# A change to a kernel

A Trainium2 kernel in raw Bass. Each change is traced through the code before it is run; then its result is given, and at the end why.

## The inputs

From the reference program:

~~~python
D_MODEL = 1024
BATCH = 1
SEQ = 1024
DEPTH = 1
DEC_BATCH = 8
DEC_SEQ = 4
PAST_LEN = 1024
PAGE_SIZE = 128
PLE_DIM = 256
GROUP_W = D_MODEL // 4
CONV_W = 3
POOL_WINDOWS = (2, 4, 8, 16)
POOL_GW = GROUP_W // len(POOL_WINDOWS)
POOL_BUF = max(POOL_WINDOWS) - 1
DSA_HEADS = 4
DSA_HD = GROUP_W // DSA_HEADS
IDX_HEADS = 8
IDX_HD = 64
IDX_SCALE = IDX_HEADS ** -0.5 * IDX_HD ** -0.5
TOPK_MAX = 256
DIFF_HEADS = 4
DIFF_VD = GROUP_W // DIFF_HEADS
DIFF_QD = DIFF_VD // 2
D_FF = 2816
Q_BLOCK = 128
EPS = 1e-6
SPLIT_SIZES = (GROUP_W, GROUP_W, GROUP_W,
               GROUP_W,
               DSA_HEADS * DSA_HD, DSA_HD, DSA_HD,
               IDX_HEADS * IDX_HD, IDX_HEADS, IDX_HD,
               DIFF_HEADS * 2 * DIFF_QD, DIFF_HEADS * 2 * DIFF_QD, DIFF_HEADS * DIFF_VD)
D_IN = sum(SPLIT_SIZES)
kernel_name = 'hymba_style_hybrid_decode_step'
~~~

The reference program's inputs, by name, type and shape:

~~~text
x_prompt: float32 [1, 1024, 1024]
x_sample: float32 [8, 4, 1024]
state_conv_a: float32 [1, 8, 2, 256]
state_pool: float32 [1, 8, 15, 256]
state_ffn: float32 [1, 8, 2, 2816]
cache_c_k: float32 [80, 1, 128, 64]
cache_c_v: float32 [80, 1, 128, 64]
cache_c_idx: float32 [80, 1, 128, 64]
cache_d_k: float32 [80, 1, 128, 4, 64]
cache_d_v: float32 [80, 1, 128, 4, 64]
page_table: int32 [8, 8]
p_prompt: float32 [1, 1, 1024, 256]
p_sample: float32 [1, 8, 4, 256]
norm_mix: float32 [1, 1024]
w_in: float32 [1, 1024, 2760]
conv_a: float32 [1, 3, 256]
pool_maps: float32 [1, 4, 64, 64]
pool_scale: float32 [1, 256]
diff_lambda: float32 [1, 4, 32]
diff_subln: float32 [1, 64]
w_out: float32 [1, 1024, 1024]
norm_ffn: float32 [1, 1024]
w_gate: float32 [1, 1024, 2816]
w_up: float32 [1, 1024, 2816]
conv_ffn: float32 [1, 3, 2816]
w_down: float32 [1, 2816, 1024]
norm_ple: float32 [1, 1024]
w_ple_gate: float32 [1, 1024, 1024]
w_ple: float32 [1, 256, 1024]
norm_final: float32 [1024]
~~~

## The kernel

This version passes the check below. Parts that the changes do not touch are left out, as marked.

~~~python
import math
from contextlib import ExitStack
import numpy as np
import concourse.bass as bass
from concourse import mybir
P = 128
D = 1024
KC = D // P
SEQ, DB, DT = 1024, 8, 4
NS = DB * DT
NT = SEQ + NS
TC = NT // 3
QT = SEQ // P
PAST, PAGE = 1024, 128
NPG = PAST // PAGE
NK = PAST + NS
# ... lines 17 to 19 left out
TOPK = 256
HD = 64
# ... lines 22 to 27 left out
BIG = 1e30
GB, GC, GH, PV = 0, 2, 4, 6
KA, KB, QI, CQ, DK, DQ, CV, DV = 8, 9, 10, 14, 16, 18, 20, 21
# ... lines 31 to 37 left out
TILES = list(range(TOPK // P, QT))
SC_AT = {i: sum((j + 1) * P for j in TILES if j < i) for i in TILES}
# ... lines 40 to 45 stand in the diff
def layout(pieces):
    at, out = 0, {}
    for name, n in pieces:
        out[name] = (at, n)
        at += n
# ... lines 51 to 62 stand in the diff
            return ctx.enter_context(nc.sbuf_tensor(name, shape, dt))
        def sem(name):
            return ctx.enter_context(nc.semaphore(name))
        arena_at = (nc.sbuf_base + 31) // 32 * 32
        arena = sb("arena", [P, 2 * KC * NT])
# ... lines 68 to 70 left out
        def carve(n):
            taken[0] += n
            assert taken[0] <= 2 * KC * NT
            return arena[:, taken[0] - n:taken[0]]
        vtok = carve((QT + 1) * 384).rearrange("p (t f) -> p t f", f=384)
        SC = carve(SC_N)
        YF = carve(SC_N)
        YY = YF.bitcast(u16)
        y_hi, y_lo = YY[:, 0:SC_N], YY[:, SC_N:2 * SC_N]
        kring = carve(2 * NPG * PAGE).rearrange("p (s g c) -> p s g c", s=2, c=PAGE)
# ... lines 81 to 87 stand in the diff
        cf = carve(4)
        rs4 = carve(20)
        lamw = carve(4)
        CP = carve(P)
        newcp = carve(NS)
# ... lines 93 to 99 left out
        pages = sb("pages", [P, 3 * 2 * KC * P])
# ... lines 101 to 107 left out
        TN = sb("TN", [P, 3, NT])
        small = sb("small", [P, 40])
        ps = [ctx.enter_context(nc.psum_tensor(f"ps{j}", [P, 4, 512], f32)) for j in range(2)]
        def c_(name, rows=P):
            at, n = CONST[name]
            return cst[0:rows, at:at + n]
# ... lines 114 to 116 left out
        class Chain:
            def __init__(self, eng, name):
                self.eng, self.sem, self.n = eng, sem(name), 0
            def link(self, ins):
# ... lines 121 to 126 stand in the diff
        ones_set = sem("ones_set")
        w_raw = [sem("w_raw0"), sem("w_raw1")]
# ... lines 129 to 135 left out
        def split_lo(dve, n, slot):
            dve.wait_ge(w_hi, n + 1)
            nc.vector.tensor_tensor(wl[:, slot], wr[:, slot], wh[:, slot].bitcast(f32), ALU.subtract).then_inc(w_lo, 1)
# ... lines 139 to 144 left out
        class Norm:
            def __init__(self, name, src, gain, split=True):
                self.src, self.gain, self.split = src, p_(gain), split
                self.sq, self.sum, self.stat = sem(name + "_squares"), sem(name + "_sums"), sem(name + "_stat")
# ... lines 149 to 151 left out
            def act(self, act, ready):
                for k in range(KC):
                    ready(act, k)
                    if k >= 3:
                        act.wait_ge(self.sum, k - 2)
                    dst = TN[:, 0] if k == 0 else TN[:, 1 + k % 2]
                    nc.scalar.activation(dst, self.src(k), ACT.Square).then_inc(self.sq, 1)
# ... lines 159 to 162 left out
                if self.split:
                    for k in range(KC):
                        act.wait_ge(self.xn, k + 1)
                        nc.scalar.activation(xh[:, k], TN[:, 1 + k % 2], ACT.Copy).then_inc(self.hi, 1)
            def dve(self, dve):
                for k in range(1, KC):
                    dve.wait_ge(self.sq, k + 1)
                    if k > 1:
                        dve.wait_ge(self.sum, k - 1)
                    nc.vector.tensor_tensor(TN[:, 0], TN[:, 0], TN[:, 1 + k % 2], ALU.add).then_inc(self.sum, 1)
# ... lines 173 to 178 left out
                for k in range(KC):
# ... lines 180 to 183 left out
                    if self.split:
                        dve.wait_ge(self.hi, k + 1)
                        nc.vector.tensor_tensor(xl[:, k], TN[:, 1 + k % 2], xh[:, k].bitcast(f32),
                                                ALU.subtract).then_inc(self.lo, 1)
# ... lines 188 to 195 left out
            def pe(self, pe):
                pe.wait_ge(self.sum, KC - 1)
# ... lines 198 to 221 left out
            last.then_inc(w_used, 1)
        relu = TN[:, 0:2]
# ... lines 224 to 233 stand in the diff
        idx_mm, idx_relu, idx_acc = sem("idx_product"), sem("idx_relu"), sem("idx_sum")
        d_mixed, maps_mm, maps_cp = sem("pool_input"), sem("pool_mapped"), sem("pool_copied")
        lam_sum, lam_exp = sem("lambda_sums"), sem("lambda_exps")
        IDX = [(i, h) for i in TILES for h in range(IDXH)]
        def causal(i):
            return CM[:, SEQ - (i + 1) * P:SEQ]
        def scores(j):
            if j < len(TILES):
                i = TILES[j]
                return SC_AT[i], (i + 1) * P, P
            return SC_S, NK, NS
# ... lines 245 to 252 stand in the diff
        def maps_of(n):
            return 1 if ITEMS[n][0] == "dsa" else 2
        def unit(n, m=0):
            return sum(maps_of(a) for a in range(n)) + m
        def tile_no(n):
            return sum(ITEMS[a][0] in PROMPT for a in range(n)) // 4
        def sample_no(n):
            return sum(ITEMS[a][0] not in PROMPT for a in range(n))
        def ends_tile(n):
            return ITEMS[n][0] in PROMPT and ITEMS[n][2] == 3
# ... lines 263 to 265 left out
        exp_done = sem("exponentials")
# ... lines 267 to 273 left out
        yt_ready = sem("tile_output")
        o_tr = sem("tile_transposed")
        o_cp = sem("tile_stored")
        def flat(pair, rows=slice(0, P)):
# ... lines 278 to 287 left out
        def pe_idx(pe):
            for u, (i, h) in enumerate(IDX):
                if u >= 2:
                    pe.wait_ge(idx_relu, u - 1)
                half = slice(HD * (h % 2), HD * (h % 2) + HD)
                keys = KA if h % 2 else KB
                S = (i + 1) * P
# ... lines 295 to 308 left out
        def pe_logits(pe, n):
            kind, i, h = ITEMS[n]
            for m in range(maps_of(n)):
# ... lines 312 to 315 left out
                if kind in PROMPT:
                    S = (i + 1) * P
                    if kind == "diff":
                        r = HD * (h % 2) + 32 * m
                        part, q, k = slice(r, r + 32), DQ + h // 2, DK + h // 2
                    else:
                        part, q, k = slice(HD * (h % 2), HD * (h % 2) + HD), CQ + h // 2, KB if h % 2 else KA
# ... lines 323 to 347 left out
        def pe_outputs(pe, n):
            kind, i, h = ITEMS[n]
            pe.wait_ge(p_cp, n + 1)
            pt = PT[:, n % 2]
            if kind in PROMPT:
                if h == 0 and tile_no(n) >= 2:
                    pe.wait_ge(o_cp, tile_no(n) - 1)
                v = P + HD * h if kind == "diff" else 0
                for b in range(i + 1):
                    last = nc.tensor.matmul(bank(6 + tile_no(n) % 2)[:, h * HD:(h + 1) * HD], pt[:, b * P:(b + 1) * P],
                                            vtok[:, b, v:v + HD], start=b == 0, stop=b == i)
            else:
                for c in range(2):
                    for g in range(NPG + 1):
                        rows = P if g < NPG else NS
                        if kind == "sdiff":
                            v = diff_pages(i, g // 4)[:, g % 4, 256 + c * P:256 + (c + 1) * P] if g < NPG else vtok[0:NS, QT, P + c * P:P + (c + 1) * P]
# ... lines 365 to 370 left out
        def pe_transposes(pe, n):
            kind, i, h = ITEMS[n]
# ... lines 373 to 386 left out
        def pe_item(pe, n):
# ... lines 388 to 393 left out
            if 0 <= n - 4 < NI and ends_tile(n - 4):
                tile = tile_no(n - 4)
                pe.wait_ge(yt_ready, tile + 1)
# ... lines 397 to 404 left out
        def act_idx(act):
            for u, (i, h) in enumerate(IDX):
                S = (i + 1) * P
                act.wait_ge(idx_mm, u + 1)
                if u >= 2:
                    act.wait_ge(idx_acc, u - 1)
                nc.scalar.activation(relu[:, u % 2, 0:S], flat(u % 2)[:, 0:S], ACT.Relu, scale=IDX_SCALE).then_inc(idx_relu, 1)
# ... lines 412 to 424 left out
        def act_item(act, n):
            if 0 <= n - 2 < NI and ITEMS[n - 2][0] not in PROMPT:
                kind, i, h = ITEMS[n - 2]
# ... lines 428 to 430 left out
                else:
                    o = bank(5)[0:HD, 0:32].rearrange("p (b h t) -> p h b t", b=2, h=4)
                    for h in range(4):
                        half = slice(HD * (h % 2), HD * (h % 2) + HD)
                        last = nc.scalar.activation(samples(Z[half, GH + h // 2])[:, 2 * i:2 * i + 2], o[:, h], ACT.Copy)
                last.then_inc(so_cp, 1)
            if n < NI:
                kind, i, h = ITEMS[n]
                act.wait_ge(neg_max, n + 1)
                prompt = kind in PROMPT
                rows, S = (P, (i + 1) * P) if prompt else (32, NK)
                for m in range(maps_of(n) if prompt else 1):
                    col = 2 * (n % 2) + m
                    p = Pb[0:rows, n % 2, m, 0:S]
                    last = nc.scalar.activation(p, p, ACT.Exp, bias=nm[0:rows, col:col + 1], scale=SCALE[kind], accum_out=sm[0:rows, col:col + 1])
                last.then_inc(exp_done, 1)
            if 0 <= n - 1 < NI:
                kind, i, h = ITEMS[n - 1]
# ... lines 449 to 455 left out
                        last = nc.scalar.activation(pt[:, b * P:b * P + w], bank(4 + b // 4)[:, 0:w], ACT.Copy)
                else:
# ... lines 458 to 463 stand in the diff
                act.wait_ge(o_tr, tile + 1)
                for j in range(2):
                    src = bank(6 + tile % 2)[:, 256 + j * P:256 + (j + 1) * P]
                    dst = Z[:, (PV if kind == "diff" else GH) + j, i * P:(i + 1) * P]
# ... lines 468 to 474 stand in the diff
                if u:
                    dve.wait_ge(idx_acc, u)
# ... lines 477 to 482 stand in the diff
            Us, Ts = (a[:, 2 + SEQ:n].rearrange("p (b t) -> p b t", t=6) for a in (U, T))
            st = p_("st_conv").rearrange("p (c b t) -> p c b t", c=2, t=2)[:, c]
            w = p_("conv_a")[:, 3 * c:3 * c + 3]
            tok = lambda slot: Z[:, slot, SEQ:NT].rearrange("p (b t) -> p b t", t=DT)
# ... lines 487 to 533 left out
        def dve_lambda(dve, link):
# ... lines 535 to 537 left out
            nc.vector.tensor_tensor_reduce(out=small[:, 0:32], in0=lp[:, 64:96], in1=lp[:, 96:128], scale=1.0, scalar=0.0,
                                           op0=ALU.mult, op1=ALU.add, accum_out=lamw[:, 1:2]).then_inc(lam_sum, 1)
            dve.wait_ge(lam_exp, 1)
            link(nc.vector.tensor_tensor(small[:, 32:33], lamw[:, 3:4], lamw[:, 2:3], ALU.subtract))
# ... lines 542 to 621 stand in the diff
            if n >= 2:
                dve.wait_ge(p_tr, n - 1)
            for m in range(maps_of(n)):
                u = unit(n, m)
                dve.wait_ge(qk_mm, u + 1)
                src, top = flat(u % 2), mx[:, c + m:c + m + 1]
                if kind in PROMPT:
                    S = (i + 1) * P
                    mask = causal(i) if kind == "diff" or i not in TILES else SC[:, SC_AT[i]:SC_AT[i] + S]
                    last = nc.vector.tensor_tensor_reduce(out=Pb[:, n % 2, m, 0:S], in0=src[:, 0:S], in1=mask, scale=1.0,
                                                          scalar=-3e38, op0=ALU.add, op1=ALU.max, accum_out=top)
                elif m == 1 and kind == "sdiff":
                    last = nc.vector.tensor_tensor_reduce(out=Pb[0:32, n % 2, 0, PAST:NK], in0=src[0:32, 0:NS],
                                                          in1=c_("dmask", NS)[:, i * NS:(i + 1) * NS], scale=1.0,
                                                          scalar=-3e38, op0=ALU.add, op1=ALU.max, accum_out=top[0:32])
                else:
                    at, w = (PAST, NS) if m else (0, PAST)
                    last = nc.vector.tensor_scalar(Pb[0:32, n % 2, 0, at:at + w], src[0:32, 0:w], 0.0, -3e38, ALU.add, ALU.max,
                                                   accum_out=top[0:32])
                last.then_inc(row_max, 1)
            dve.wait_ge(row_max, unit(n) + maps_of(n))
            k = maps_of(n)
            if kind not in PROMPT:
                link(nc.vector.tensor_tensor(mx[0:32, c:c + 1], mx[0:32, c:c + 1], mx[0:32, c + 1:c + 2], ALU.max))
# ... lines 646 to 670 stand in the diff
            dve.wait_ge(pv_mm, n + 1)
            if tile >= 1:
# ... lines 673 to 680 stand in the diff
                dve.wait_ge(head_rstd, tile + 1)
# ... lines 682 to 697 stand in the diff
        ka_new, dk_new = ex[:, 768:800], ex[:, 800:864].rearrange("p (c t) -> p c t", c=2)
# ... lines 699 to 702 left out
        def diff_pages(b, half):
            at = (b % 2) * NPG * 512 + half * 2048
            x = pages[:, at:at + 2048] if at < 6144 else kflat[:, 0:2048]
            return x.rearrange("p (g c) -> p g c", c=512)
        def dsa_pages(j, b):
            at = ((j % 2) * 2 + b) * NPG * 192
# ... lines 709 to 715 stand in the diff
        pt_in = sem("page_table_loaded")
        zeroed, copied, wcol_mm, wsel_set = sem("sample_zeroed"), sem("sample_copied"), sem("wcol_product"), sem("wsel_set")
        sidx_mm, sidx_relu, sscore_mm, sscored = sem("sidx_product"), sem("sidx_relu"), sem("sscore_product"), sem("sample_scored")
        dsq, dsum_mm, dmean, drstd, dy = sem("dhead_squares"), sem("dhead_sums"), sem("dhead_means"), sem("dhead_rstd"), sem("dhead_out")
        COLS = [(0, 512), (512, 512), (1024, NS)]
        def load_page(sp, dst, src_of, no, done):
            page = sp.value_load(ptab[0:1, bass.ds(no, 1)], min_val=0, max_val=d["c_pages"].shape[0] - 1)
            sp.dma_start(dst, src_of(bass.ds(page, 1))).then_inc(done, 16)
        def sp_idx_pages(sp):
            sp.wait_ge(pt_in, 16)
            sp.wait_ge(w_used, NZ)
            for b in range(DB):
                if b >= 2:
                    sp.wait_ge(sidx_mm, b - 1)
# ... lines 730 to 732 left out
        def item_no(kind, i):
            return ITEMS.index((kind, i, 0))
        def sp_diff_pages(sp):
# ... lines 736 to 741 stand in the diff
                    load_page(sp, diff_page(b, g), lambda i: d["d_pages"][i].rearrange("o p c -> p (o c)"), b * NPG + g, d_in[b % 2])
        def sp_dsa_pages(sp):
            sp.wait_ge(pv_mm, item_no("sdiff", DB - 1) + 1)
            for j in range(DB // 2):
                if j >= 2:
                    sp.wait_ge(pv_mm, item_no("sdsa", j - 2) + 1)
# ... lines 748 to 751 left out
        def act_sample_copies(act):
            act.wait_ge(zeroed, 1)
            act.wait_ge(outs_stored, 16 * 7)
            for h in range(IDXH):
                half = slice(HD * (h % 2), HD * (h % 2) + HD)
                last = nc.scalar.activation(qis[HD:P, :, h], samples(Z[half, QI + h // 2]), ACT.Copy)
            last.then_inc(copied, 1)
            for h in range(4):
                half = slice(HD * (h % 2), HD * (h % 2) + HD)
# ... lines 761 to 764 left out
            for c in range(2):
                for r in range(4):
                    part = slice(32 * r, 32 * r + 32)
# ... lines 768 to 771 left out
            nc.scalar.activation(dk_new, Z[:, DK:DK + 2, SEQ:NT], ACT.Copy).then_inc(copied, 1)
# ... lines 773 to 776 left out
        def dve_wsel(dve, link):
            dve.wait_ge(wcol_mm, 1)
            for g in range(2):
                link(nc.vector.tensor_tensor_reduce(out=small[:, 20:28], in0=bank(7)[:, 8 * g:8 * g + 8], in1=c_("hsel"), scale=1.0,
                                                    scalar=0.0, op0=ALU.mult, op1=ALU.add, accum_out=wcol[:, g:g + 1]))
                nc.vector.tensor_scalar(wsel[:, g], c_(f"sel{g}"), wcol[:, g:g + 1], None, ALU.mult).then_inc(wsel_set, 1)
        def pe_sidx(pe, b):
            pe.wait_ge(k_in[b % 2], 16 * NPG * (b // 2 + 1))
            if b == 0:
                pe.wait_ge(copied, 1)
                pe.wait_ge(maps_cp, 2)
                pe.wait_ge(v_cp, QT + 1)
# ... lines 789 to 808 left out
        def dve_sscore(dve):
            dve.wait_ge(sscore_mm, 1)
            for j, (a, w) in enumerate(COLS[:2]):
                nc.vector.tensor_copy(SC[0:NS, SC_S + a:SC_S + a + w], bank(j)[0:NS, 0:w])
            nc.vector.tensor_tensor(SC[0:NS, SC_S + PAST:SC_N], bank(2)[0:NS, 0:NS], c_("newmask", NS), ALU.add).then_inc(sscored, 1)
        TAIL = FIRST_DSA + 4
        def act_sdiff_tail(act):
            act.wait_ge(dsum_mm, 1)
            nc.scalar.activation(omean, bank(5)[:, 0:64], ACT.Identity, bias=eps[:, :], scale=1.0 / HD).then_inc(dmean, 1)
        def dve_sdiff_sum(dve, link):
            dve.wait_ge(so_cp, DB)
            O = so.rearrange("p b (c r) -> p c b r", c=2)
            o = od.rearrange("p (c b t) -> p c b t", c=2, t=DT)
            for h in range(4):
                c, half = h // 2, slice(HD * (h % 2), HD * (h % 2) + HD)
                last = nc.vector.tensor_tensor(o[half, c], O[half, c, :, 8 * h:8 * h + 4], O[half, c, :, 8 * h + 4:8 * h + 8], ALU.add)
            link(last)
            nc.vector.tensor_tensor(osqs, od, od, ALU.mult).then_inc(dsq, 1)
        def dve_sdiff_out(dve):
            dve.wait_ge(drstd, 1)
            for c in range(2):
                nc.vector.scalar_tensor_tensor(Z[:, PV + c, SEQ:NT], od[:, 32 * c:32 * c + 32], subln[:, :],
                                               orstd[:, 32 * c:32 * c + 32], ALU.mult, ALU.mult).then_inc(dy, 1)
        def pool_sdiff_tail(pool):
            pool.wait_ge(dmean, 1)
            nc.gpsimd.tensor_tensor(orstd, omean, neghalf[:, 0:1].to_broadcast([P, 64]), ALU.pow).then_inc(drstd, 1)
        def pe_sdiff_tail(pe):
            pe.wait_ge(dsq, 1)
            nc.tensor.matmul(bank(5)[:, 0:64], c_("headones"), osqs, start=True, stop=True).then_inc(dsum_mm, 1)
        H = Z[:, 8:16]
# ... lines 839 to 871 left out
        def act_mixers(act):
            act.wait_ge(dy, 2)
            act.wait_ge(so_cp, sample_no(NI))
            act.wait_ge(o_cp, 2 * QT)
            for k in range(KC):
                nc.scalar.activation(xh[:, k], Z[:, k], ACT.Copy).then_inc(y_hi_cp, 1)
        def dve_mixers(dve):
            for k in range(KC):
                dve.wait_ge(y_hi_cp, k + 1)
                nc.vector.tensor_tensor(xl[:, k], Z[:, k], xh[:, k].bitcast(f32), ALU.subtract).then_inc(y_lo_cp, 1)
        def pool_reload(pool):
            pool.wait_ge(pv_mm, NI)
            for k in range(KC):
                pool.dma_start(H[:, k], d["xT"][k]).then_inc(x_again[k], 16)
        def pe_out(pe):
            pe.wait_ge(y_lo_cp, KC)
            for m in range(KC):
                n = W_OUT + m
                pe.wait_ge(w_lo, n + 1)
# ... lines 891 to 900 stand in the diff
        def act_out(act):
# ... lines 902 to 906 left out
        def dve_out(dve):
            for m in range(KC):
                dve.wait_ge(w_used, W_OUT + m + 1)
                dve.wait_ge(x_again[m], 16)
                nc.vector.tensor_tensor(by_bank(H[:, m]), by_bank(H[:, m]), ps[(W_OUT + m) % 2][:, 0:3, 0:TC], ALU.add).then_inc(h_out, 1)
# ... lines 912 to 919 left out
        def pe_gate_up(pe, g):
            for f in (2 * g, 2 * g + 1):
# ... lines 922 to 925 left out
                block_product(n).then_inc(w_used, 1)
# ... lines 927 to 929 left out
                block_product(n + 1).then_inc(w_used, 1)
# ... lines 931 to 997 left out
        def dve_down(dve, g):
            for m in range(KC):
                for c in range(3):
# ... lines 1001 to 1004 left out
                    cols = H[:, m, c * TC:(c + 1) * TC]
# ... lines 1006 to 1108 left out
        def _(pool):
# ... lines 1110 to 1119 left out
            for dst, src in outs:
                pool.dma_start(dst, src).then_inc(outs_stored, 16)
            for tile in range(QT):
                pool.wait_ge(ss_ready, tile + 1)
                nc.gpsimd.tensor_tensor(rs4[:, 16:20], rs4[:, 12:16], neghalf[:, 0:4], ALU.pow).then_inc(head_rstd, 1)
# ... lines 1125 to 1179 left out
        def _(dve):
# ... lines 1181 to 1185 left out
            for n in range(2):
                split_lo(dve, n, n)
# ... lines 1188 to 1194 stand in the diff
                    dve_conv(dve, link, n - 13)
                if n in (15, 17):
                    dve_pool(dve, link, (n - 15) // 2)
            dve.wait_ge(outs_stored, 16 * 7)
            dve.wait_ge(v_cp, QT + 1)
            nc.vector.memset(ex[:, 0:768], 0.0).then_inc(zeroed, 1)
            dve.wait_ge(masks_set, 2)
            nc.vector.tensor_scalar(CP, CM[:, SEQ - P:SEQ], BIG, None, ALU.add)
# ... lines 1203 to 1214 stand in the diff
                    dve_sdiff_out(dve)
            dve_mixers(dve)
            for n in (W_OUT, W_OUT + 1):
                split_lo(dve, n, n % 2)
# ... lines 1219 to 1233 left out
        def _(pe):
# ... lines 1235 to 1247 left out
            pe.wait_ge(v_cp, QT + 1)
# ... lines 1249 to 1291 left out
def constants():
    c = np.zeros((P, CONST_N), np.float32)
    def put(name, a):
        at, n = CONST[name]
        c[0:a.shape[0], at:at + n] = a
# ... lines 1297 to 1314 left out
    put("inv_w", 1.0 / win)
    cnt = np.minimum(win[:, :, None], np.arange(1, 17)[None, None])
    put("inv_cnt", (1.0 / cnt).reshape(P, 32))
    valid = np.stack([i * P + row + 1 for i in TILES] + [PAST + row % DT + 1], 1)
# ... lines 1319 to 1324 stand in the diff
    def put(name, a):
        at, n = PARAM[name]
        p[0:a.shape[0], at:at + n] = a.reshape(a.shape[0], n)
    put("g_mix", i["norm_mix"][0].reshape(KC, P).T)
# ... lines 1329 to 1334 left out
    put("subln", np.tile(i["diff_subln"][0], 2)[:, None])
# ... lines 1336 to 1395 left out
~~~

## The check

Each version is built for the chip and then run in the instruction-level simulator with its race detector on. The run must end, and the outputs must be finite and agree with the reference within bounds. A version can fail by a data race, a semaphore race, a deadlock, NaN or inf, wrong values, a read of memory that it has not written, or a refusal by the build. The simulator fills memory that was never written with NaN and refuses most reads of bytes that still belong to an earlier tile.

## Change 1, to the kernel above

~~~diff
--- before.py
+++ after.py
@@ -40,6 +40,8 @@
 SC_S = sum((j + 1) * P for j in TILES)
 SC_N = SC_S + NK
 NTOP = len(TILES) + 1
+ACT_TOP = [NTOP - 2, NTOP - 3, NTOP - 4]
+DVE_TOP = [NTOP - 1, 0, 2, 1]
 NW = NZ + KC + 3 * FC + 2 + KC
 OUTS = {"y": (KC, P, NT), "st_mix": (P, 2, 1 + DB, 17), "st_ffn": (P, FC, 1 + DB, 2), "c_k": (HD, NT), "c_v": (HD, NT),
         "c_idx": (HD, NT), "d_k": (2, P, NT), "d_v": (2, P, NT)}
@@ -51,12 +53,13 @@
     return out, at
 CONST, CONST_N = layout([("ident", P), ("hsel", 8), ("sel0", 32), ("sel1", 32), ("e0", P), ("e1", P),
                          ("rep", P), ("newmask", NS), ("dmask", DB * NS), ("lam_a", 1), ("lam_b", 1),
-                         ("inv_w", 2), ("inv_cnt", 32), ("headones", P), ("kneg", NTOP), ("kdiff", NTOP)])
+                         ("inv_w", 2), ("inv_cnt", 32), ("headones", P), ("kneg", NTOP), ("kdiff", NTOP), ("kmul", NTOP), ("kadd", NTOP)])
 PARAM, PARAM_N = layout([("g_mix", KC), ("g_ffn", KC), ("g_ple", KC), ("g_final", KC), ("conv_a", 6),
                          ("pool_scale", 2), ("conv_ffn", FC * 3), ("subln", 1), ("lam", P),
                          ("maps", 2 * P), ("st_conv", 2 * DB * 2), ("st_pool", 2 * DB * 15)])
 def build(nc, d):
-    f32, f32r, i32, u16 = mybir.dt.float32, mybir.dt.float32r, mybir.dt.int32, mybir.dt.uint16
+    f32, f32r, i32 = mybir.dt.float32, mybir.dt.float32r, mybir.dt.int32
+    u16, bf16 = mybir.dt.uint16, mybir.dt.bfloat16
     ALU, ACT, AX = mybir.AluOpType, mybir.ActivationFunctionType, mybir.AxisListType
     with ExitStack() as ctx:
         def sb(name, shape, dt=f32):
@@ -81,7 +84,7 @@
         qis = carve(IDXH * NS).rearrange("p (b h t) -> p b h t", b=DB, h=IDXH)
         wsel = carve(2 * NS).rearrange("p (g t) -> p g t", g=2)
         wcol = carve(2)
-        tk = carve(12 * NTOP).rearrange("p (a j) -> p a j", j=NTOP)
+        tk = carve(13 * NTOP).rearrange("p (a j) -> p a j", j=NTOP)
         mx = carve(4)
         nm = carve(4)
         sm = carve(4)
@@ -121,6 +124,12 @@
                 self.n += 1
                 ins.then_inc(self.sem, 1)
                 self.eng.wait_ge(self.sem, self.n)
+            def mark(self, ins):
+                self.n += 1
+                ins.then_inc(self.sem, 1)
+                return self.n
+            def until(self, mark):
+                self.eng.wait_ge(self.sem, mark)
         s_const = sem("constants_loaded")
         outs_stored = sem("outputs_stored")
         x_loaded = [sem(f"x_loaded{k}") for k in range(KC)]
@@ -224,10 +233,11 @@
         CM = TN[:, 2, 0:SEQ]
         Pb = Z[:, QI:QI + 4].rearrange("p (a b) t -> p a b t", a=2)
         PT = Z[:, CV:CV + 2]
-        junk = [TN[:, 0, a * NT // 2:(a + 1) * NT // 2].bitcast(u16) for a in range(2)]
-        ones16 = TN[:, 0, NT // 2:NT].bitcast(u16)
-        ot, osq, yt = (TN[:, 1, a * 256:(a + 1) * 256] for a in range(3))
         scratch = TN[:, :, :].rearrange("p a t -> p (a t)")
+        junk = [scratch[:, 0:528].bitcast(u16), scratch[:, 528:784].bitcast(u16)]
+        act_junk = scratch[:, 784:1296].bitcast(bf16)
+        ones16 = scratch[:, 528:1056].bitcast(u16)
+        ot, osq, yt = (scratch[:, 1344 + a * 256:1600 + a * 256] for a in range(3))
         samples = lambda a: a[:, SEQ:NT].rearrange("p (b t) -> p b t", t=DT)
         v_tr, v_cp = sem("v_transposed"), sem("v_copied")
         masks_set = sem("masks_set")
@@ -245,8 +255,9 @@
         ITEMS = []
         for i in range(QT):
             ITEMS += [("diff", i, h) for h in range(4)] + [("sdiff", i, 0)]
-        for i in range(QT):
-            ITEMS += [("dsa", i, h) for h in range(4)] + ([("sdsa", i // 2, 0)] if i % 2 else [])
+        pairs = iter(range(DB // 2))
+        for i in [*range(1, QT), 0]:
+            ITEMS += [("dsa", i, h) for h in range(4)] + ([("sdsa", next(pairs), 0)] if i in (1, 3, 5, 6) else [])
         NI = len(ITEMS)
         PROMPT = ("diff", "dsa")
         FIRST_DSA = ITEMS.index(("dsa", 0, 0))
@@ -458,6 +469,8 @@
                     nc.scalar.activation(pt[:, 0:NPG * 32], bank(4)[:, 0:NPG * 32], ACT.Copy)
                     last = nc.scalar.activation(pt[0:NS, NPG * 32:NPG * 32 + 32], bank(4)[0:NS, NPG * 32:NPG * 32 + 32], ACT.Copy)
                 last.then_inc(p_cp, 1)
+            if bit_of(n):
+                act_counts(act, n)
             if 0 <= n - 4 < NI and ends_tile(n - 4):
                 kind, i, h = ITEMS[n - 4]
                 tile = tile_no(n - 4)
@@ -468,7 +481,7 @@
                     last = nc.scalar.activation(dst, src, ACT.Copy, scale=subln[:, :] if kind == "diff" else 1.0)
                 last.then_inc(o_cp, 1)
         subln = sb("subln", [P, 1])
-        def dve_idx(dve):
+        def dve_idx(dve, link):
             for u, (i, h) in enumerate(IDX):
                 at, S = SC_AT[i], (i + 1) * P
                 dve.wait_ge(idx_relu, u + 1)
@@ -477,6 +490,10 @@
                 before = causal(i) if h == 0 else SC[:, at:at + S]
                 nc.vector.scalar_tensor_tensor(SC[:, at:at + S], relu[:, u % 2, 0:S], vtok[:, i, HD + h:HD + h + 1], before,
                                                ALU.mult, ALU.add).then_inc(idx_acc, 1)
+                if i > TILES[0] and h % 2:
+                    if h == 1:
+                        dve.wait_ge(idx_acc, u - h)
+                    top_sign(dve, link, TILES.index(i) - 1, h // 2)
         def dve_conv(dve, link, c):
             n = 2 + SEQ + DB * 6
             U, T = scratch[:, 0:n], scratch[:, n:2 * n]
@@ -542,80 +559,122 @@
             link(nc.vector.tensor_scalar(small[:, 32:33], small[:, 32:33], -LAM_INIT, None, ALU.add))
             nc.vector.tensor_scalar(subln[:, :], p_("subln"), 1.0 - LAM_INIT, None, ALU.mult)
             link(nc.vector.scalar_tensor_tensor(small[:, 33:34], c_("lam_b"), small[:, 32:33], c_("lam_a"), ALU.mult, ALU.add))
-        CNT, POS, SGN, KK, THI, CAND, GE, TLO, NEED, TMAG, THR = range(11)
+        CNT, POS, SGN, KK, THI, CAND, GE, TLO, NEED, TMAG, THR, RANK, NBIAS = range(13)
         def col(a, j=None, rows=P):
             return tk[0:rows, a] if j is None else tk[0:rows, a, j:j + 1]
-        def count(j, src, scalar, op, out=None):
+        def count(j, src, scalar, op, out):
             at, S, rows = scores(j)
-            out = junk[0][0:rows, 0:S] if out is None else out
             scalar = scalar if type(scalar) is float else col(scalar, j, rows)
             return nc.vector.tensor_scalar(out, src[0:rows, at:at + S], scalar, 0.0, op, ALU.add, accum_out=col(CNT, j, rows))
         counted = sem("counted")
+        cand_set = sem("candidate_set")
+        act_counted = sem("act_counted")
         counts = [0]
-        def top_prepare(dve, link):
-            link(nc.vector.memset(tk[:, :, :], 0.0))
-            for j in range(NTOP):
-                link(count(j, SC, 0.0, ALU.is_ge))
-            link(nc.vector.tensor_scalar(col(POS), col(CNT), float(TOPK), None, ALU.is_ge))
-            link(nc.vector.tensor_scalar(col(SGN), col(POS), 2.0, -1.0, ALU.mult, ALU.add))
-            link(nc.vector.tensor_tensor(col(KK), col(POS), c_("kdiff"), ALU.mult))
-            link(nc.vector.tensor_tensor(col(KK), col(KK), c_("kneg"), ALU.add))
-            y = TN[:, 0]
-            for j in range(NTOP):
-                at, S, rows = scores(j)
-                link(nc.vector.tensor_scalar(y[0:rows, 0:S], SC[0:rows, at:at + S], col(SGN, j, rows), 0.0, ALU.mult, ALU.max))
+        def top_sign(dve, link, j, part):
+            at, S, rows = scores(j)
+            y = pages[:, 4096:4096 + S]
+            k = lambda a: col(a, j, rows)
+            if part == 0:
+                link(count(j, SC, 0.0, ALU.is_ge, pages[0:rows, 5152:5152 + (S + 1) // 2].bitcast(u16)[:, 0:S]))
+                link(nc.vector.tensor_scalar(k(POS), k(CNT), float(TOPK), None, ALU.is_ge))
+            elif part == 1:
+                nc.vector.tensor_scalar(k(SGN), k(POS), 2.0, -1.0, ALU.mult, ALU.add)
+                link(nc.vector.tensor_tensor(k(KK), k(POS), c_("kdiff")[0:rows, j:j + 1], ALU.mult))
+                link(nc.vector.tensor_tensor(k(KK), k(KK), c_("kneg")[0:rows, j:j + 1], ALU.add))
+            elif part == 2:
+                link(nc.vector.tensor_scalar(y[0:rows, 0:S], SC[0:rows, at:at + S], k(SGN), 0.0, ALU.mult, ALU.max))
                 w, seen = (P, CP) if rows == P else (NS, newcp)
                 link(nc.vector.tensor_tensor(y[0:rows, S - w:S], y[0:rows, S - w:S], seen[0:rows, :], ALU.min))
+            else:
                 halves = y.bitcast(u16)
                 nc.vector.tensor_copy(y_hi[0:rows, at:at + S], halves[0:rows, 1:2 * S:2])
-                link(nc.vector.tensor_copy(y_lo[0:rows, at:at + S], halves[0:rows, 0:2 * S:2]))
-        def top_bit(dve, link, src, T, b):
-            link(nc.vector.tensor_scalar(col(CAND), col(T), float(2 ** b), None, ALU.add))
-            for j in range(NTOP):
-                count(j, src, CAND, ALU.is_ge, out=junk[j % 2][0:scores(j)[2], 0:scores(j)[1]]).then_inc(counted, 1)
+                nc.vector.tensor_copy(y_lo[0:rows, at:at + S], halves[0:rows, 0:2 * S:2]).then_inc(signed, 1)
+        signed = sem("magnitudes_set")
+        HI_BITS = range(1, 16)
+        TIES = range(16, 18)
+        LO_BITS = range(18, 34)
+        MASKS = {34: NTOP - 1} | {35 + j: j for j in range(NTOP - 1)}
+        def bit_of(n):
+            if n in HI_BITS:
+                return y_hi, THI, 15 - n
+            if n in LO_BITS:
+                return y_lo, TLO, 33 - n
+            return None
+        def bits_before(n):
+            return sum(a in HI_BITS or a in LO_BITS for a in range(n))
+        def ranks(dve, link):
+            link(nc.vector.tensor_tensor(col(RANK), col(KK), c_("kmul"), ALU.mult))
+            link(nc.vector.tensor_tensor(col(RANK), col(RANK), c_("kadd"), ALU.add))
+        def top_compare(dve, n):
+            dve.wait_ge(counted, counts[0])
+            dve.wait_ge(act_counted, len(ACT_TOP) * (bits_before(n) + 1))
+            return nc.vector.tensor_tensor(col(GE), col(CNT), col(RANK), ALU.is_ge)
+        def top_take(dve, n):
+            src, T, b = bit_of(n)
+            return nc.vector.scalar_tensor_tensor(col(T), col(GE), float(2 ** b), col(T), ALU.mult, ALU.add)
+        def top_candidate(dve, n):
+            src, T, b = bit_of(n)
+            return nc.vector.tensor_scalar(col(CAND), col(T), float(2 ** b), None, ALU.add)
+        def top_bias(dve):
+            nc.vector.tensor_scalar(col(NBIAS), col(CAND), -1.0, 0.5, ALU.mult, ALU.add).then_inc(cand_set, 1)
+        def top_counts(dve, n):
+            src, T, b = bit_of(n)
+            for t, j in enumerate(DVE_TOP):
+                at, S, rows = scores(j)
+                if t >= 2:
+                    dve.wait_ge(counted, counts[0] - 1)
+                count(j, src, CAND, ALU.is_ge, junk[t % 2][0:rows, 0:S]).then_inc(counted, 1)
                 counts[0] += 1
-                dve.wait_ge(counted, counts[0] - (j < NTOP - 1))
-            link(nc.vector.tensor_tensor(col(GE), col(CNT), col(KK), ALU.is_ge))
-            link(nc.vector.scalar_tensor_tensor(col(T), col(GE), float(2 ** b), col(T), ALU.mult, ALU.add))
-        def top_middle(dve, link):
-            for j in range(NTOP):
+        def act_counts(act, n):
+            src, T, b = bit_of(n)
+            act.wait_ge(cand_set, bits_before(n) + 1)
+            for t, j in enumerate(ACT_TOP):
                 at, S, rows = scores(j)
-                link(count(j, y_hi, THI, ALU.is_gt))
+                before = bits_before(n) * len(ACT_TOP) + t
+                if before:
+                    act.wait_ge(act_counted, before)
+                nc.scalar.activation(act_junk[:, 0:S], src[:, at:at + S], ACT.Sign, bias=col(NBIAS, j),
+                                     accum_out=col(CNT, j)).then_inc(act_counted, 1)
+        def top_ties(dve, link, n):
+            tiles = range(4) if n == TIES[0] else range(4, NTOP)
+            for j in tiles:
+                at, S, rows = scores(j)
+                link(count(j, y_hi, THI, ALU.is_gt, junk[0][0:rows, 0:S]))
                 last = nc.vector.scalar_tensor_tensor(y_lo[0:rows, at:at + S], y_hi[0:rows, at:at + S], col(THI, j, rows),
                                                       y_lo[0:rows, at:at + S], ALU.is_equal, ALU.mult)
             link(last)
-            link(nc.vector.tensor_tensor(col(KK), col(KK), col(CNT), ALU.subtract))
-        def top_finish(dve, link):
+            if n == TIES[-1]:
+                link(nc.vector.tensor_tensor(col(KK), col(KK), col(CNT), ALU.subtract))
+                ranks(dve, link)
+        def top_thresholds(dve, link):
             nc.vector.memset(ones16, 1.0)
             bits = col(TMAG).bitcast(u16)
             nc.vector.tensor_copy(bits[:, 1:2 * NTOP:2], col(THI))
             link(nc.vector.tensor_copy(bits[:, 0:2 * NTOP:2], col(TLO)))
             link(nc.vector.tensor_tensor(col(THR), col(TMAG), col(SGN), ALU.mult))
-            for j in range(NTOP):
-                at, S, rows = scores(j)
-                count(j, SC, THR, ALU.is_gt, out=y_hi[0:rows, at:at + S])
-                last = nc.vector.tensor_scalar(y_lo[0:rows, at:at + S], SC[0:rows, at:at + S], col(THR, j, rows), None, ALU.is_equal)
-            link(last)
-            link(nc.vector.tensor_scalar(col(NEED), col(CNT), -1.0, float(TOPK), ALU.mult, ALU.add))
-            for j in range(NTOP):
-                at, S, rows = scores(j)
-                cols = (slice(0, rows), slice(at, at + S))
-                link(nc.vector.tensor_tensor_scan(junk[0][0:rows, 0:S], ones16[0:rows, 0:S], y_lo[cols], 0.0, ALU.mult, ALU.add))
-                link(nc.vector.scalar_tensor_tensor(y_lo[cols], junk[0][0:rows, 0:S], col(NEED, j, rows), y_lo[cols],
-                                                    ALU.is_le, ALU.mult))
-                link(nc.vector.scalar_tensor_tensor(SC[cols], y_hi[cols], -1.0, y_lo[cols], ALU.add, ALU.add))
-                link(nc.vector.tensor_scalar(SC[cols], SC[cols], BIG, None, ALU.mult))
+        def top_mask(dve, link, j):
+            at, S, rows = scores(j)
+            cols = (slice(0, rows), slice(at, at + S))
+            count(j, SC, THR, ALU.is_gt, out=y_hi[cols])
+            link(nc.vector.tensor_scalar(y_lo[cols], SC[cols], col(THR, j, rows), None, ALU.is_equal))
+            nc.vector.tensor_scalar(col(NEED, j, rows), col(CNT, j, rows), -1.0, float(TOPK), ALU.mult, ALU.add)
+            link(nc.vector.tensor_tensor_scan(junk[0][0:rows, 0:S], ones16[0:rows, 0:S], y_lo[cols], 0.0, ALU.mult, ALU.add))
+            link(nc.vector.scalar_tensor_tensor(y_lo[cols], junk[0][0:rows, 0:S], col(NEED, j, rows), y_lo[cols], ALU.is_le, ALU.mult))
+            link(nc.vector.scalar_tensor_tensor(SC[cols], y_hi[cols], -1.0, y_lo[cols], ALU.add, ALU.add))
+            link(nc.vector.tensor_scalar(SC[cols], SC[cols], BIG, None, ALU.mult))
         def top_step(dve, link, n):
             if n == 0:
-                top_prepare(dve, link)
-            elif n < 16:
-                top_bit(dve, link, y_hi, THI, 15 - n)
-            elif n == 16:
-                top_middle(dve, link)
-            elif n < 33:
-                top_bit(dve, link, y_lo, TLO, 32 - n)
-            elif n == 33:
-                top_finish(dve, link)
+                for j in (NTOP - 2, NTOP - 1):
+                    for part in range(4):
+                        top_sign(dve, link, j, part)
+                dve.wait_ge(signed, NTOP)
+                ranks(dve, link)
+            elif n in TIES:
+                top_ties(dve, link, n)
+            elif n in MASKS:
+                if n == min(MASKS):
+                    top_thresholds(dve, link)
+                top_mask(dve, link, MASKS[n])
         def dve_maxima(dve, link, n):
             kind, i, h = ITEMS[n]
             c = 2 * (n % 2)
@@ -646,25 +705,52 @@
                 k = 1
             rows = P if kind in PROMPT else 32
             nc.vector.tensor_scalar(nm[0:rows, c:c + k], mx[0:rows, c:c + k], -SCALE[kind], None, ALU.mult).then_inc(neg_max, 1)
-        def dve_combine(dve, link, n):
-            kind, i, h = ITEMS[n]
-            S, c = (i + 1) * P, 2 * (n % 2)
-            dve.wait_ge(exp_done, n + 1)
+        def sum_col(n):
+            return 4 * (tile_no(n) % 2) + ITEMS[n][2]
+        def dve_item(dve, chain, n):
+            link = chain.link
+            if n < NI:
+                dve_maxima(dve, link, n)
+            kind, i, h = ITEMS[n - 1] if 0 <= n - 1 < NI else (None, 0, 0)
+            S, c = (i + 1) * P, 2 * ((n - 1) % 2)
+            if kind:
+                dve.wait_ge(exp_done, n)
             if kind == "diff":
-                link(nc.vector.reciprocal(cf[:, c:c + 2], sm[:, c:c + 2]))
-                p0, p1 = (Pb[:, n % 2, m, 0:S] for m in range(2))
-                nc.vector.tensor_scalar(p0, p0, cf[:, c:c + 1], None, ALU.mult)
-                link(nc.vector.tensor_tensor(cf[:, c + 1:c + 2], cf[:, c + 1:c + 2], small[:, 32:33], ALU.mult))
+                a = sum_col(n - 1)
+                nc.vector.reciprocal(rs4[:, a:a + 1], sm[:, c:c + 1])
+                inverse = chain.mark(nc.vector.reciprocal(cf[:, c + 1:c + 2], sm[:, c + 1:c + 2]))
+            last_bit = bit_of(n - 1)
+            if last_bit:
+                compared = chain.mark(top_compare(dve, n - 1))
+            if kind == "diff":
+                chain.until(inverse)
+                ratio = chain.mark(nc.vector.scalar_tensor_tensor(cf[:, c + 1:c + 2], cf[:, c + 1:c + 2], sm[:, c:c + 1],
+                                                                  small[:, 32:33], ALU.mult, ALU.mult))
+            if last_bit:
+                chain.until(compared)
+                taken_bit = chain.mark(top_take(dve, n - 1))
+            if kind == "diff":
+                chain.until(ratio)
+                p0, p1 = (Pb[:, (n - 1) % 2, m, 0:S] for m in range(2))
                 nc.vector.scalar_tensor_tensor(p0, p1, cf[:, c + 1:c + 2], p0, ALU.mult, ALU.add).then_inc(combined, 1)
             elif kind == "dsa":
-                a = 4 * (i % 2) + h
+                a = sum_col(n - 1)
                 nc.vector.reciprocal(rs4[:, a:a + 1], sm[:, c:c + 1]).then_inc(combined, 1)
-            else:
-                k, p = cf[0:32, c:c + 1], Pb[0:32, n % 2, 0, 0:NK]
+            elif kind:
+                k, p = cf[0:32, c:c + 1], Pb[0:32, (n - 1) % 2, 0, 0:NK]
                 link(nc.vector.reciprocal(k, sm[0:32, c:c + 1]))
                 if kind == "sdiff":
                     link(nc.vector.tensor_tensor(k, k, small[0:32, 33:34], ALU.mult))
                 nc.vector.tensor_scalar(p, p, k, None, ALU.mult).then_inc(combined, 1)
+            if last_bit:
+                chain.until(taken_bit)
+            if bit_of(n):
+                link(top_candidate(dve, n))
+                top_bias(dve)
+                top_counts(dve, n)
+            if 0 <= n - 3 < NI and ends_tile(n - 3):
+                dve_tile_output(dve, link, n - 3)
+            top_step(dve, link, n)
         def dve_tile_output(dve, link, n):
             kind, i, h = ITEMS[n]
             tile = tile_no(n)
@@ -673,8 +759,10 @@
                 dve.wait_ge(o_tr, tile)
             heads = lambda x: x.rearrange("p (h d) -> p h d", d=HD)
             o = heads(bank(6 + tile % 2)[:, 0:256])
+            a = 4 * (tile % 2)
+            inverse = rs4[:, a:a + 4].unsqueeze(2).to_broadcast([P, 4, HD])
             if kind == "diff":
-                link(nc.vector.tensor_copy(heads(ot), o))
+                link(nc.vector.tensor_tensor(heads(ot), o, inverse, ALU.mult))
                 link(nc.vector.tensor_tensor(osq, ot, ot, ALU.mult))
                 link(nc.vector.tensor_reduce(rs4[:, 8:12], heads(osq), AX.X, ALU.add))
                 nc.vector.tensor_scalar(rs4[:, 12:16], rs4[:, 8:12], 1.0 / HD, EPS, ALU.mult, ALU.add).then_inc(ss_ready, 1)
@@ -682,16 +770,7 @@
                 nc.vector.tensor_tensor(heads(yt), heads(ot), rs4[:, 16:20].unsqueeze(2).to_broadcast([P, 4, HD]),
                                         ALU.mult).then_inc(yt_ready, 1)
             else:
-                a = 4 * (i % 2)
-                nc.vector.tensor_tensor(heads(yt), o, rs4[:, a:a + 4].unsqueeze(2).to_broadcast([P, 4, HD]),
-                                        ALU.mult).then_inc(yt_ready, 1)
-        def dve_item(dve, link, n):
-            if n < NI:
-                dve_maxima(dve, link, n)
-            if 0 <= n - 1 < NI:
-                dve_combine(dve, link, n - 1)
-            if 0 <= n - 3 < NI and ends_tile(n - 3):
-                dve_tile_output(dve, link, n - 3)
+                nc.vector.tensor_tensor(heads(yt), o, inverse, ALU.mult).then_inc(yt_ready, 1)
         ex = Z[:, DV + 1]
         qcz = ex[0:HD, 0:256].rearrange("p (b r) -> p b r", r=32)
         qdz = ex[:, 256:768].rearrange("p (c b r) -> p c b r", c=2, r=32)
@@ -709,7 +788,7 @@
             return pages[:, at:at + NPG * 192].rearrange("p (g c) -> p g c", c=192)
         so = Z[:, GH + 1, 512:1024].rearrange("p (b c) -> p b c", b=DB)
         od, osqs, omean, orstd = (Z[:, GH, 512 + 64 * a:576 + 64 * a] for a in range(4))
-        srelu = YF[:, 0:2 * NK].rearrange("p (g k) -> p g k", g=2)
+        srelu = PT
         k_in = [sem("idx_pages0"), sem("idx_pages1")]
         d_in = [sem("diff_pages0"), sem("diff_pages1")]
         c_in = [sem("dsa_pages0"), sem("dsa_pages1")]
@@ -736,6 +815,7 @@
             for b in range(DB):
                 if b == 1:
                     sp.wait_ge(sidx_mm, DB)
+                    sp.wait_ge(signed, NTOP)
                 if b >= 2:
                     sp.wait_ge(pv_mm, item_no("sdiff", b - 2) + 1)
                 for g in range(NPG):
@@ -891,10 +971,11 @@
                 if m >= 2:
                     pe.wait_ge(h_out, m - 1)
                 block_product(n).then_inc(w_used, 1)
-        def block_product(n):
+        def block_product(n, pe=None, ready=None):
             slot = n % 2
-            for c in range(3):
-                for k in range(KC):
+            for k, c in [(k, c) for k in range(KC) for c in range(3)] if ready else [(k, c) for c in range(3) for k in range(KC)]:
+                    if ready and c == 0:
+                        pe.wait_ge(ready, k + 1)
                     last = three_pass(ps[slot][:, c, 0:TC], lambda w: w[:, slot, k], lambda x: x[:, k, c * TC:(c + 1) * TC],
                                       k == 0, k == KC - 1)
             return last
@@ -1188,7 +1269,8 @@
             with dve.Fori(1, 6) as j:
                 for slot in range(2):
                     split_lo(dve, 2 * j + slot, slot)
-            link = Chain(dve, "dve_chain").link
+            chain = Chain(dve, "dve_chain")
+            link = chain.link
             for n in range(12, NZ):
                 split_lo(dve, n, n % 2)
                 if n in (13, 14):
@@ -1203,12 +1285,11 @@
             link(nc.vector.tensor_scalar(newcp, c_("newmask"), BIG, None, ALU.add))
             dve_lambda(dve, link)
             dve_wsel(dve, link)
-            dve_idx(dve)
+            link(nc.vector.memset(tk[:, :, :], 0.0))
+            dve_idx(dve, link)
             dve_sscore(dve)
             for n in range(NI + 5):
-                dve_item(dve, link, n)
-                if n < FIRST_DSA:
-                    top_step(dve, link, n)
+                dve_item(dve, chain, n)
                 if n == TAIL:
                     dve_sdiff_sum(dve, link)
                 if n == TAIL + 2:
@@ -1319,6 +1400,9 @@
     kneg = valid - TOPK + 1
     put("kneg", kneg)
     put("kdiff", TOPK - kneg)
+    by_act = np.isin(np.arange(NTOP), ACT_TOP)
+    put("kmul", np.broadcast_to(np.where(by_act, 2.0, 1.0), (P, NTOP)))
+    put("kadd", np.broadcast_to(np.where(by_act, [-(i + 1.0) * P for i in TILES] + [0.0], 0.0), (P, NTOP)))
     return c
 def parameters(i):
     p = np.zeros((P, PARAM_N), np.float32)
~~~

### Trace

1. Diff in order.
 - ACT_TOP and DVE_TOP split the seven top-k tiles between engines. CONST gains kmul and kadd. tk goes from 12 to 13 rows. Chain gains `mark` and `until`.
 - junk, act_junk, ones16, ot, osq and yt are re-placed inside TN.
 - ITEMS: the dsa tiles now run 1..7 and then 0, with sdsa after tiles 1, 3, 5 and 6.
 - act_item calls `act_counts`. dve_idx interleaves `top_sign`, which uses pages 4096 onward.
 - The top-k code is restructured with semaphores `cand_set`, `act_counted` and `signed`. dve_combine is merged into dve_item, and the inverse softmax sum moves into the tile output through rs4.
 - srelu moves to PT. sp_diff_pages waits on `signed`. block_product gains an optional order. constants() fills kmul and kadd.

2. Tile split. TILES is 2..7, so NTOP = 7. ACT_TOP is [5,4,3] and DVE_TOP is [6,0,2,1]; together they cover all seven. With Sign and bias 0.5 - cand, the accumulator gives 2·count - S. The test count >= K becomes acc >= 2K - S, with kmul 2 and kadd -(i+1)·128. For j=5, i=7 this is -1024, which matches S.

3. Scratch widths. junk[0] is 528 words, or 1056 u16, and serves j=6 (1056) and j=2 (640). junk[1] is 256 words, or 512 u16, and serves j=0 (384) and j=1 (512). act_junk is 512 words, or 1024 bf16, and the largest S is 1024. It spans 784:1296, clear of ot at 1344. yt ends at 2112, where CM begins. All of these fit.

4. Does ones16 (528:1056) overwrite act_junk in use? Its memset runs at n=34. dve_item(34) first runs top_compare for bit 33, which waits `act_counted` at 3·31 = 93, the last one. Bits are n=1..15 and 18..33, 31 in all. The wait closes it.

5. Can the bit loop hang? At n=1, DVE issues maxima(1), waits exp_done 1, sets the candidate (`cand_set` 1) and counts. ACT in act_item(1) needs neg_max 2 and combined for item 0, both issued by DVE before that point or without needing the counts. It then waits cand_set 1 and adds three. DVE at n=2 waits `counted` 4 and `act_counted` 3. The middle trip n=18 has bits_before 15, so ACT waits cand_set 16 and DVE later waits 48. These agree, and there is no cycle.

6. Same-engine reads of fresh columns: GE is marked and awaited before top_take, T is awaited before top_candidate, and CAND is linked before top_bias and the counts. The ACT writes of CNT are awaited before GE. These are closed.

7. top_sign writes pages 4096:5152 and 5152 onward (528 words at most, ending at 5680 < 6144). Diff pages for b=0 take 0:4096. b=1 starts at 4096 and waits `signed` >= NTOP. j=0..4 run in dve_idx and j=5,6 at n=0, giving seven increments. The kernel passes that wait because the signs do not depend on b=1.

8. rs4: the sum column is 4·(tile%2)+h. Tile t is output three steps after its last item, and tile t+2 starts later than that. The columns are not reused early.

9. Masks: n=34 makes j=6 and n=35..40 make j=0..5. Diff and sdiff fill items 0..39. The dsa items are then tile 1 at 40..43, sdsa 44, tile 2 at 45..48, tile 3 at 49..52, sdsa 53, tile 4 at 54..57, tile 5 at 58..61, sdsa 62, tile 6 at 63..66, sdsa 67, tile 7 at 68..71, tile 0 at 72..75. NI = 76. sdsa 44 needs mask 6, and tile 2 at 45 needs mask 0. Both are ready.

10. What else depends on that order? `FIRST_DSA = ITEMS.index(("dsa", 0, 0))` stands unchanged in the diff's context. It was 40 and is now 72. `TAIL = FIRST_DSA + 4` is therefore 76, where it was 44. The DVE loop is range(81), so n=76 and n=78 are still reached. Does anything occupy the tail's buffers by then?

11. The tail reads `so = Z[:, GH + 1, 512:1024]` and writes od and its companions in `Z[:, GH, 512 + 64 * a:576 + 64 * a]`, that is GH 512:768. ACT stores dsa tiles with `dst = Z[:, (PV if kind == "diff" else GH) + j, i * P:(i + 1) * P]`. Tile 4 goes to 512:640, tile 5 to 640:768, tile 6 to 768:896 and tile 7 to 896:1024, in both GH and GH+1. With the old TAIL of 44, no dsa tile past 0 had been stored. Now tile 4 is stored in act_item(61), as its last item is 57, and tile 7 in act_item(75), as its last item is 71. All four fall before or around the tail.

12. Is the tile 7 store ordered with the DVE read? dve_item(76) waits `exp_done` >= 76, the exponential of item 75. In act_item(75) that exponential comes first, and the tile store sits at the end behind `act.wait_ge(o_tr, tile + 1)`. dve_maxima is not called at 76, and n-3 = 73 ends no tile. dve_sdiff_sum then waits `so_cp` >= DB = 8, a count reached by the eight sdiff items long before, near act_item 41. DVE waits `o_tr` next only at n=78. None of these waits covers the store completing in act_item(75). The tensor_tensor reading `O[half, c, :, ...]` covers all b, and b=6,7 are GH+1 columns 896:1024, exactly what ACT writes for j=1. The Trainium skill's architecture overview says engines run in parallel and meet only through semaphores, so the pair is unordered.

13. Values as well: b=0..5 of so have been overwritten by tiles 4, 5 and 6 on every schedule, and the od, osqs, omean and orstd writes destroy stored dsa outputs in GH 512:768, which act_mixers reads later. The outputs would be finite but wrong. That shows only at the final comparison.

14. srelu in PT: shape [P, 2, 1056] equals the needed 2·NK. pe_sidx waits v_cp, so the transposes that read CV are done. The left-out tail calls on ACT, PE and Pool cannot order the DVE read, because its own waits are printed.

15. Weighing: the overwrite of so gives wrong values with certainty at the end. The unordered ACT write and DVE read near n=76 comes earlier, and the race detector should report it. The forecast is a data race, with wrong values behind it.

Verdict before the run: it fails with a data race (chance of passing: 3 in 100).

### Result

The version produced NaN or inf.

~~~text
NonfiniteError: arena has 96 nan elements, 10.714285714285714%
~~~

## Trying a fix

The message counts 96 NaN elements, and 96 / 0.10714 = 896 = 128 x 7: one whole column group of `tk`, whose sample column j=6 has 128 - 32 = 96 rows outside `rows`. The change computes KK in `top_sign` on `0:rows` only, so those rows keep the memset's 0. CNT and RANK are 0 there, GE is 1 at every bit, THI becomes 0x7FFF and TLO 0xFFFF. `top_thresholds` joins them into 0x7FFFFFFF, a NaN, and multiplies it into THR. The repair restores the positive `kneg` rank on all rows. The order fault of steps 10 to 13 lies behind it: the tail must run before tile 4 is stored. At 44 it would meet sdsa item 44 in bank(5), so 48 follows that copy, with `so_cp` awaited to DB + 1.

~~~diff
--- before.py
+++ after.py
@@ -261,5 +261,5 @@
         NI = len(ITEMS)
         PROMPT = ("diff", "dsa")
-        FIRST_DSA = ITEMS.index(("dsa", 0, 0))
+        FIRST_DSA = ITEMS.index(("dsa", 1, 0))
         def maps_of(n):
             return 1 if ITEMS[n][0] == "dsa" else 2
@@ -580,6 +580,6 @@
             elif part == 1:
                 nc.vector.tensor_scalar(k(SGN), k(POS), 2.0, -1.0, ALU.mult, ALU.add)
-                link(nc.vector.tensor_tensor(k(KK), k(POS), c_("kdiff")[0:rows, j:j + 1], ALU.mult))
-                link(nc.vector.tensor_tensor(k(KK), k(KK), c_("kneg")[0:rows, j:j + 1], ALU.add))
+                link(nc.vector.tensor_tensor(col(KK, j), col(POS, j), c_("kdiff")[:, j:j + 1], ALU.mult))
+                link(nc.vector.tensor_tensor(col(KK, j), col(KK, j), c_("kneg")[:, j:j + 1], ALU.add))
             elif part == 2:
                 link(nc.vector.tensor_scalar(y[0:rows, 0:S], SC[0:rows, at:at + S], k(SGN), 0.0, ALU.mult, ALU.max))
@@ -892,10 +892,10 @@
                 nc.vector.tensor_copy(SC[0:NS, SC_S + a:SC_S + a + w], bank(j)[0:NS, 0:w])
             nc.vector.tensor_tensor(SC[0:NS, SC_S + PAST:SC_N], bank(2)[0:NS, 0:NS], c_("newmask", NS), ALU.add).then_inc(sscored, 1)
-        TAIL = FIRST_DSA + 4
+        TAIL = FIRST_DSA + 8
         def act_sdiff_tail(act):
             act.wait_ge(dsum_mm, 1)
             nc.scalar.activation(omean, bank(5)[:, 0:64], ACT.Identity, bias=eps[:, :], scale=1.0 / HD).then_inc(dmean, 1)
         def dve_sdiff_sum(dve, link):
-            dve.wait_ge(so_cp, DB)
+            dve.wait_ge(so_cp, DB + 1)
             O = so.rearrange("p b (c r) -> p c b r", c=2)
             o = od.rearrange("p (c b t) -> p c b t", c=2, t=DT)
~~~

Unused rows get ranks of at least 770 against a count of 0, so GE, both threshold halves and THR stay 0 there. TAIL becomes 48: the ninth `so_cp` comes in act_item(46), while tile 4 is stored only in act_item(61) and the next sample item is 53. The risk is in left-out call sites, which likely place the ACT and PE tail relative to TAIL, and in later faults that the NaN hid. No buffer grows. Chance of passing: 68 in 100.

The patched version passed the check.

The pass confirms that the NaN is gone with a positive rank on all rows. It tested neither the index, TAIL 48 nor `DB + 1` alone, and nothing ran on a chip. The rank hunk cures its fault, and the index and TAIL together put the tail before tile 4. The clash in `bank(5)` at 44 is a guess at left-out call sites, so 48 and the longer wait may be more order than needed. The tail gives up starting four items earlier. POS and SGN still keep zeros in the unused rows, harmlessly.

## Why change 1 failed

A full-column operation also computes on the rows that no tile uses, so the values left there must keep every checked result finite. Before the change, `c_("kneg")` was added to the whole of `col(KK)`, which kept the unused rows from taking a bit. Every later printed use of THR for the sample tile takes 32 rows, so by the code this NaN would reach no output on a chip; the checker objects to the NaN itself.

A second fault stood behind it, by the code and not shown by a run. An index that means "the first item of a phase" must follow the new order of the list. Until the change, `("dsa", 0, 0)` was that item, and the tail read `so` before any dsa tile was stored there.

The trace in hindsight. Step 2 tested "For j=5, i=7 this is -1024" and let a correct rank for a full tile settle the column. It never asked what rows 32 to 127 of j = 6 hold, although `k = lambda a: col(a, j, rows)` stands beside full-column `col(CNT)` and `col(RANK)`. Step 6 checked the order of these operands, not the rows written.

Step 15 consequently ranked a hazard at n = 76 first, while the bad threshold forms on every schedule at n = 34.

The stale `FIRST_DSA` of steps 10 to 13 is real by the code, but the NaN stopped the check before it could show. In the patched version `ITEMS.index(("dsa", 1, 0))` gives 40 and TAIL is 48, before tile 4 is stored in act_item(61). The trace did not ask about `bank(5)`: the new order puts an sdsa item at 44, the old TAIL, so restoring that number alone calls for a look at who uses the bank then.

To carry over. When a whole-column update becomes a per-tile one limited to `rows`, carry the initial value of the remaining rows through every later full-column compare and bit reinterpretation. A zero count against a zero rank passes `is_ge`.
